# A change to a kernel

A Trainium2 kernel in Tile. Each change is traced through the code before it is run; then its result is given, and at the end why.

## The inputs

From the reference program:

~~~python
D_MODEL = 1024
BATCH = 1
SEQ = 512
DEPTH = 2
N_MEM = 256
DA_HEADS = 4
DA_HEAD_DIM = 64
DA_V_DIM = 2 * DA_HEAD_DIM
DA_WIDTH = DA_HEADS * DA_V_DIM
LRU_WIDTH = 512
LRU_BLOCKS = 8
LRU_BLOCK = LRU_WIDTH // LRU_BLOCKS
LRU_C = 8.0
CONV_WIDTH = 4
CONV_LEFT = 2
CONV_RIGHT = 1
MIX_WIDTH = DA_WIDTH + LRU_WIDTH
IN_WIDTH = 3 * DA_WIDTH + 2 * LRU_WIDTH
ROPE_THETA = 500000.0
ROPE_DIM = DA_HEAD_DIM // 4
X_HEADS = 4
X_HEAD_DIM = D_MODEL // X_HEADS
D_FF = 4 * D_MODEL
Q_BLOCK = 128
EPS = 1e-6
kernel_name = "hybrid_diffattn_rglru_memory_encoder"
_drawn_inputs = setup_inputs
def setup_inputs(seed: int = 0) -> dict:
    key = jax.random.key(seed)
    ks = iter(jax.random.split(key, 64))
    f32 = jnp.float32
    def nrm(shape, scale):
        return jax.random.normal(next(ks), shape, f32) * scale
    def gain(shape):
        return 1.0 + 0.02 * jax.random.normal(next(ks), shape, f32)
    u = jax.random.uniform(next(ks), (DEPTH, 2, LRU_WIDTH), f32, 0.9, 0.999)
    a0 = u ** (1.0 / LRU_C)
    lru_a_param = jnp.log(a0) - jnp.log1p(-a0)
    offs = jax.random.randint(next(ks), (BATCH, 1), 0, 1024, dtype=jnp.int32)
    positions = jnp.arange(SEQ, dtype=jnp.int32)[None, :] + offs
    return {
        "x": nrm((BATCH, SEQ, D_MODEL), 1.0),
        "mem": nrm((BATCH, N_MEM, D_MODEL), 1.0),
        "positions": positions,
        "g_mix": gain((DEPTH, D_MODEL)),
        "w_in": nrm((DEPTH, D_MODEL, IN_WIDTH), D_MODEL ** -0.5),
        "da_lq1": nrm((DEPTH, DA_HEAD_DIM), 0.1),
        "da_lk1": nrm((DEPTH, DA_HEAD_DIM), 0.1),
        "da_lq2": nrm((DEPTH, DA_HEAD_DIM), 0.1),
        "da_lk2": nrm((DEPTH, DA_HEAD_DIM), 0.1),
        "da_subln_g": gain((DEPTH, DA_V_DIM)),
        "lru_conv_w": nrm((DEPTH, CONV_WIDTH, LRU_WIDTH), CONV_WIDTH ** -0.5),
        "lru_conv_b": nrm((DEPTH, LRU_WIDTH), 0.01),
        "lru_w_r": nrm((DEPTH, 2, LRU_BLOCKS, LRU_BLOCK, LRU_BLOCK), LRU_BLOCK ** -0.5),
        "lru_b_r": nrm((DEPTH, 2, LRU_BLOCKS, LRU_BLOCK), 0.01),
        "lru_w_i": nrm((DEPTH, 2, LRU_BLOCKS, LRU_BLOCK, LRU_BLOCK), LRU_BLOCK ** -0.5),
        "lru_b_i": nrm((DEPTH, 2, LRU_BLOCKS, LRU_BLOCK), 0.01),
        "lru_a_param": lru_a_param,
        "lru_norm_g": gain((DEPTH, LRU_WIDTH)),
        "w_out": nrm((DEPTH, MIX_WIDTH, D_MODEL), MIX_WIDTH ** -0.5),
        "g_xq": gain((DEPTH, D_MODEL)),
        "g_mem": gain((DEPTH, D_MODEL)),
        "xa_wq": nrm((DEPTH, D_MODEL, D_MODEL), D_MODEL ** -0.5),
        "xa_wk": nrm((DEPTH, D_MODEL, D_MODEL), D_MODEL ** -0.5),
        "xa_wv": nrm((DEPTH, D_MODEL, D_MODEL), D_MODEL ** -0.5),
        "xa_wo": nrm((DEPTH, D_MODEL, D_MODEL), D_MODEL ** -0.5),
        "g_mlp": gain((DEPTH, D_MODEL)),
        "mlp_w1": nrm((DEPTH, D_MODEL, D_FF), D_MODEL ** -0.5),
        "mlp_w2": nrm((DEPTH, D_FF, D_MODEL), D_FF ** -0.5),
        "g_final": gain((D_MODEL,)),
    }
def setup_inputs(seed=0):
    import zlib
    import numpy as np
    out = dict(_drawn_inputs(seed))
    spreads = {}
    factors = {'da_lq2': 8.0,
     'da_subln_g': 4.642,
     'lru_b_r': 8.0,
     'lru_b_i': 8.0,
     'lru_norm_g': 4.228,
     'g_xq': 8.0,
     'g_mem': 8.0,
     'g_mlp': 2.695,
     'g_final': 2.751}
    for name, (base, spread) in spreads.items():
        noise = np.random.default_rng([zlib.crc32(name.encode()), seed]).standard_normal(out[name].shape)
        drawn = base * np.exp(spread * noise) if base else spread * noise
        out[name] = __import__('jax').numpy.asarray(drawn.astype(out[name].dtype))
    for name, factor in factors.items():
        out[name] = (out[name] * factor).astype(out[name].dtype)
    return out
~~~

## The kernel

This version passes the check below. Parts that the changes do not touch are left out, as marked.

~~~python
# ... lines 1 to 5 stand in the diff
from concourse import mybir
from concourse.masks import make_identity
F32 = mybir.dt.float32
F32R = mybir.dt.float32r
I32 = mybir.dt.int32
AF = mybir.ActivationFunctionType
ALU = mybir.AluOpType
AX = mybir.AxisListType
P = 128
S = 512
D = 1024
KD = D // P
NMEM = 256
DEPTH = 2
EPS = 1e-6
T_FM = 0
# ... lines 22 to 29 left out
T_G = 124
NT = 126
# ... lines 32 to 37 stand in the diff
               ("conv_b", 4), ("b_r", 8), ("b_i", 8), ("norm_g", 4), ("subln", 1),
               ("lq", 2), ("lk", 2)):
# ... lines 40 to 43 left out
P_A = P_FINAL + 8
NPAR = P_A + DEPTH * 8
# ... lines 46 to 48 left out
def _parts(v, n, bits=12):
    out = []
    for _ in range(n):
        e = math.floor(math.log2(abs(v))) - (bits - 1)
        p = round(v / 2.0 ** e) * 2.0 ** e
# ... lines 54 to 96 stand in the diff
    def split_scaled(dst_hi, dst_lo, src, sc):
        A.activation(dst_hi, src, AF.Copy, scale=sc)
# ... lines 99 to 149 stand in the diff
            self.acc, self.last, self.n = None, None, 0
        def add(self, ch, n=S):
            sq = T()
            A.activation(sq[:, :n], ch, AF.Square)
            if self.last is not None:
                if self.acc is None:
                    self.acc = self.last
                else:
                    V.tensor_tensor(self.acc[:, :n], self.acc[:, :n], self.last[:, :n], op=ALU.add)
# ... lines 159 to 176 stand in the diff
        hi, lo = R(), R()
        split_scaled(hi, lo, x[c], pc(l, gname, c))
        nrm.add(x[c])
# ... lines 180 to 187 stand in the diff
            V.tensor_scalar_mul(ang[:, :, f], pf, INV_FREQ[f])
        MAGIC = 12582912.0
# ... lines 190 to 212 left out
        V.tensor_tensor(k0, k0, tmp, op=ALU.add)
        V.tensor_scalar_mul(tmp, tmp, -1.0)
        for kk, s in ((k0, pi2[1]), (k1, c11 * pi2[2]), (k2, c22 * pi2[3]), (k0, pi2[2]),
                      (k1, c11 * pi2[3]), (k0, pi2[3])):
# ... lines 217 to 232 stand in the diff
            V.tensor_tensor(Cv[:, :, j, 0:8], cs, rb8, op=ALU.mult)
            V.tensor_copy(Cv[:, :, j, 8:16], Cv[:, :, j, 0:8])
            V.tensor_copy(Cv[:, :, j, 16:64], rb48)
            V.tensor_tensor(Sv[:, :, j, 8:16], sn, rb8, op=ALU.mult)
            V.tensor_scalar_mul(Sv[:, :, j, 0:8], Sv[:, :, j, 8:16], -1.0)
# ... lines 238 to 255 stand in the diff
        V.tensor_tensor(e, z, z, op=ALU.mult)
        V.tensor_scalar_mul(q, e, 1.0 / 17.0)
        for k in (15, 13, 11, 9, 7, 5, 3):
            V.scalar_tensor_tensor(q, q, 1.0 / k, e, op0=ALU.add, op1=ALU.mult)
# ... lines 260 to 267 stand in the diff
    SHUF = [(i + 8 if i < 8 else i - 8) if i < 16 else i for i in range(32)]
    def v_products(l, xget):
        pms = [MM(), MM(), MM(), AT()]
        for t in range(4):
            hi, lo = weight(l, T_V + t)
            for k2 in range(2):
                k = 2 * t + k2
                xh, xl = xget(k)
                wh = hi[:, k2 * S:(k2 + 1) * S]
# ... lines 277 to 285 stand in the diff
        for c in range(4):
            hi, lo = R(), R()
            split_scaled(hi, lo, pms[c], rt[:, c:c + 1])
            out.append((hi, lo))
        return out
# ... lines 291 to 297 stand in the diff
        cc = T()
        A.activation(cc, xb[:, 0:S], AF.Identity, scale=pc(l, "conv_w", c), bias=pc(l, "conv_b", c))
# ... lines 300 to 302 left out
        ch, cl = R(), R()
        split(ch, cl, cc)
        return cc, ch, cl
    def lru_pair(l, pr, conv, neg, posi):
        gh, gl = weight(l, T_G + pr)
        gs = {}
        for c2 in range(2):
            c = 2 * pr + c2
            cc, ch, cl = conv[c]
            for d in range(2):
# ... lines 313 to 323 stand in the diff
                yield
        av = {}
        for c2 in range(2):
            for d in range(2):
# ... lines 328 to 335 stand in the diff
        yield
        ys = []
        for c2 in range(2):
# ... lines 339 to 345 stand in the diff
                else:
                    V.tensor_tensor_scan(t[:, ::-1], a[:, ::-1], u[:, ::-1], 0.0,
                                         op0=ALU.mult, op1=ALU.add)
# ... lines 349 to 352 left out
    def lru_gelu(l, c, xs, rb, y):
        pm = MM()
# ... lines 355 to 361 stand in the diff
        for y in ys:
            nrm.add(y)
# ... lines 364 to 371 left out
    def qk_one(l, t, xs, Cr, Sr, scale):
        pm = MM()
# ... lines 374 to 376 left out
        V.tensor_tensor(q, pm, Cr, op=ALU.mult)
        G.tensor_tensor(sh, sh, Sr, op=ALU.mult)
        V.tensor_tensor(q, q, sh, op=ALU.add)
        hi, lo = R(), R()
        if scale is None:
            split(hi, lo, q)
        else:
            A.activation(hi, q, AF.Copy, scale=scale)
# ... lines 385 to 391 stand in the diff
        dm(out=b(m0[64:128, :]), in_=b(ql[0:64, :]))
        dm(out=b(m1[0:64, :]), in_=b(ql[64:128, :]))
        dm(out=b(m1[64:128, :]), in_=b(qh[64:128, :]))
        yield
        kh, kl = qk_one(l, T_FM + 2 * h + 1, xs, Cr, Sr, None)
        s0, s1 = R(), R()
        dm(out=b(s0[0:64, :]), in_=b(kh[0:64, :]))
        dm(out=b(s0[64:128, :]), in_=b(kh[0:64, :]))
        dm(out=b(s1[0:64, :]), in_=b(kh[64:128, :]))
# ... lines 401 to 455 stand in the diff
            h = self.h
            pth, ptl = self.pt.pop(half)
            oo = self.o[:, half * 256:(half + 1) * 256]
# ... lines 459 to 476 stand in the diff
            y = rsqrt_small(ms, 4, "dn")
            V.tensor_tensor(y, y, r1, op=ALU.mult)
# ... lines 479 to 488 left out
    def residual_fm(l, t, xs, c, order=range(KD)):
        pm = MM()
        gemm_fm(l, t, xs, pm, order)
        V.tensor_tensor(x[c], x[c], pm, op=ALU.add)
# ... lines 493 to 502 stand in the diff
        if not mem_st:
            nrm = Norm()
# ... lines 505 to 515 stand in the diff
        ms = []
        for k2 in range(4):
            hi, lo = R(), R()
# ... lines 519 to 524 left out
        for h in range(4):
            pm = MM()
# ... lines 527 to 537 left out
        pms = [[MM(), MM()], [MM(), AT()]]
        for k in range(8):
            hi, lo = weight(l, T_VX + k)
            mh, ml = ms[k]
            for c in range(2):
# ... lines 543 to 551 stand in the diff
        for c in range(2):
            row = []
# ... lines 554 to 560 left out
    def x_q(l, h, xs, rb, out):
        for i in range(2):
            pm = MM()
# ... lines 564 to 567 left out
            split(hi, lo, t)
            out.append((hi, lo))
            yield
# ... lines 571 to 577 stand in the diff
            sc = AT()
            for qq in range(2):
                qc = 2 * half + qq
                o = sc[:, qq * 256:(qq + 1) * 256]
                for i in range(2):
# ... lines 583 to 597 stand in the diff
                V.tensor_scalar_mul(e[:, qq * 256:(qq + 1) * 256], e[:, qq * 256:(qq + 1) * 256], su[:, qq:qq + 1])
            self.e[half] = e
# ... lines 600 to 611 stand in the diff
            for i in range(2):
                pm = AT()
                for m in range(2):
# ... lines 615 to 623 stand in the diff
            return out
    def mlp1(l, bk, xs, rb):
        hid = []
        for i in range(8):
            pm = MM()
# ... lines 629 to 654 left out
    for l in range(DEPTH):
        cat = [None] * 8
        heads = {}
        pms = v_products(l, first_x if l == 0 else (lambda k: xs[k]))
        rt, rb = finish_norm(nrm)
# ... lines 660 to 664 left out
        Cr, Sr = rope_tables(sn, cs, rt)
        nlam, gsub = lam_col(l)
        conv += [lru_conv(l, c, xs, rb) for c in range(1, 4)]
        heads[0] = drain(qk_head(l, 0, xs, Cr, Sr))
        ys = drain(lru_pair(l, 0, conv, neg, posi))
        heads[1] = drain(qk_head(l, 1, xs, Cr, Sr))
        ys += drain(lru_pair(l, 1, conv, neg, posi))
# ... lines 672 to 682 left out
        def fill(n=1):
# ... lines 684 to 720 left out
        rt, rb = finish_norm(nrm)
        ox = []
        qs = []
        drain(x_q(l, 0, xs, rb, qs))
# ... lines 725 to 741 left out
        rt, rb = finish_norm(nrm)
# ... lines 743 to 755 left out
            hid = nxt
    rt, rb = finish_norm(nrm)
# ... lines 758 to 764 stand in the diff
def _layout(i):
    f = {n: np.asarray(v) for n, v in i.items()}
# ... lines 767 to 773 left out
    tiles = []
    for l in range(DEPTH):
        wi = f["w_in"][l]
        q, k, v, xb, gb = (wi[:, 512 * j:512 * (j + 1)] for j in range(5))
# ... lines 778 to 784 left out
    W = np.concatenate(tiles, 0)
    def cols(v):
        return v.reshape(-1, P).T
    par = np.zeros((P, NPAR), np.float32)
    for l in range(DEPTH):
# ... lines 790 to 804 left out
        par[:, P_A + 8 * l:P_A + 8 * l + 8] = cols(f["lru_a_param"][l])
# ... lines 806 to 812 stand in the diff
    }
# ... lines 814 to 825 left out
~~~

## The check

Each version is built for the chip and then run in the instruction-level simulator with its race detector on. The run must end, and the outputs must be finite and agree with the reference within bounds. A version can fail by a data race, a semaphore race, a deadlock, NaN or inf, wrong values, a read of memory that it has not written, or a refusal by the build. The simulator fills memory that was never written with NaN and refuses most reads of bytes that still belong to an earlier tile. Tile gives a tile its slot at its first write; tiles of one tag take their slots in the order in which the code first writes them, while other ready work may be reordered; a deadlock over slots is found when the kernel is built.

## Change 1, to the kernel above

~~~diff
--- before.py
+++ after.py
@@ -1,5 +1,7 @@
+import bisect
+import heapq
 import math
-from contextlib import ExitStack
+from contextlib import ExitStack, contextmanager
 import numpy as np
 import concourse.bass as bass
 import concourse.tile as tile
@@ -32,6 +34,9 @@
 NRAW = 3
 NR = 50
 NTMP = 15
+NSM = 40
+SPLIT_AHEAD = 8.0
+LOAD_AHEAD = 20.0
 PC = {}
 _o = 0
 for _n, _w in (("g_mix", 8), ("g_xq", 8), ("g_mem", 8), ("g_mlp", 8), ("conv_w", 16),
@@ -54,43 +59,297 @@
         out.append(p)
         v -= p
     return out
+class _View:
+    def __init__(self, root, chain=(), box=None, shape=None, plain=True):
+        self.root, self.chain, self.plain = root, chain, plain
+        self.shape = list(shape)
+        self.box = box
+    def __getitem__(self, key):
+        if not isinstance(key, tuple):
+            key = (key,)
+        box, shape = list(self.box), []
+        for d, n in enumerate(self.shape):
+            k = key[d] if d < len(key) else slice(None)
+            if isinstance(k, int):
+                a, z = k, k + 1
+            else:
+                a, z, st = k.indices(n)
+                if st < 0:
+                    a, z = z + 1, a + 1
+                shape.append(z - a)
+            if self.plain and d < 2:
+                box[2 * d], box[2 * d + 1] = self.box[2 * d] + a, self.box[2 * d] + z
+        plain = self.plain and all(not isinstance(k, int) for k in key)
+        return _View(self.root, self.chain + (("__getitem__", (key,), {}),), box, shape, plain)
+    def _then(self, name, *a, shape=None, plain=False, **k):
+        return _View(self.root, self.chain + ((name, a, k),), self.box, shape or self.shape, plain)
+    def bitcast(self, dt):
+        return self._then("bitcast", dt, plain=self.plain)
+    def unsqueeze(self, d):
+        return self._then("unsqueeze", d, shape=self.shape[:d] + [1] + self.shape[d:])
+    def to_broadcast(self, shape):
+        return self._then("to_broadcast", shape, shape=list(shape))
+    def split_free(self, *dims):
+        names = [f"d{i}" for i in range(len(dims))]
+        return self._then("rearrange", f"p ({' '.join(names)}) -> p {' '.join(names)}",
+                          shape=[self.shape[0], *dims], **dict(zip(names[:-1], dims)))
+    def real(self):
+        v = self.root.tile
+        for name, a, k in self.chain:
+            v = getattr(v, name)(*a, **k)
+        return v
+class _Root:
+    def __init__(self, tag, shape, dtype, name):
+        self.tag, self.shape, self.dtype, self.name = tag, list(shape), dtype, name
+        self.log, self.left, self.tile, self.slot, self.end = [], 0, None, None, 0.0
+class _Op:
+    __slots__ = ("eng", "calls", "dur", "key", "idx", "npred", "succ", "ready", "roots", "new",
+                 "table", "start", "end", "bytes", "preds")
+class _Engine:
+    def __init__(self, plan, name):
+        self.plan, self.name = plan, name
+    def __getattr__(self, method):
+        return lambda *a, **k: self.plan.record(self.name, method, a, k)
+class Plan:
+    LAT = 0.2
+    LOOK = 0.15
+    TABLE = 1.283
+    SETS = {"Exp": "exp", "Tanh": "exp", "Sigmoid": "sig", "Sqrt": "sqrt",
+            "Gelu_apprx_tanh": "gelu", "Sin": "sin"}
+    def __init__(self, nc, tags):
+        self.nc, self.tags = nc, tags
+        self.ops, self.roots, self.cur = [], [], None
+        self.t = 0.0
+        self.lead = 0.0
+        self.run = [None, [], []]
+        self.engines = {"pe": nc.tensor, "dve": nc.vector, "act": nc.scalar, "pool": nc.gpsimd, "sp": nc.sync}
+    def engine(self, name):
+        return _Engine(self, name)
+    def tile(self, tag, shape, dtype):
+        r = _Root(tag, shape, dtype, f"{tag}_{len(self.roots)}")
+        self.roots.append(r)
+        return _View(r, (), [0, shape[0], 0, shape[1]], shape)
+    @contextmanager
+    def group(self):
+        self.cur = "open"
+        yield
+        self.cur = None
+    @contextmanager
+    def ahead(self, us):
+        old, self.lead = self.lead, us
+        yield
+        self.lead = old
+    def cost(self, eng, m, a, k):
+        out = a[0] if a else k["out"]
+        n = 1
+        for d in out.shape[1:]:
+            n *= d
+        if eng == "pe":
+            if m == "transpose":
+                return 0.115
+            f32 = a[1].root.dtype == F32
+            return 0.21 if n < 64 else n * (0.00168 if f32 else 0.000422)
+        if eng == "act":
+            t = 0.093 + n * 0.000833
+            t += 0.093 * sum(isinstance(k.get(x), _View) for x in ("scale", "bias", "accum_out"))
+            return t
+        if eng == "dve":
+            if m == "tensor_tensor_scan":
+                return 1.12
+            if m == "tensor_scalar_mul":
+                return 0.06 + n * 0.00055
+            return 0.067 + n * 0.00105
+        if eng == "pool":
+            return 0.1 + n * (0.0022 if m != "memset" else 0.001)
+        return 0.06
+    def record(self, eng, m, a, k):
+        allv = [v for v in (*a, *k.values()) if isinstance(v, _View)]
+        out = [v for v in (a[0] if a else k["out"], k.get("accum_out")) if isinstance(v, _View)]
+        op = self.cur
+        if not isinstance(op, _Op):
+            op = _Op()
+            op.eng, op.calls, op.dur, op.idx = eng, [], 0.0, len(self.ops)
+            op.succ, op.roots, op.new, op.ready, op.preds = {}, [], [], 0.0, set()
+            op.table, op.bytes = None, 0
+            op.key = self.t - self.lead
+            self.ops.append(op)
+            if self.cur == "open":
+                self.cur = op
+        assert op.eng == eng
+        op.calls.append((m, a, k))
+        c = self.cost(eng, m, a, k)
+        op.dur += c
+        if eng == "pe":
+            self.t += c
+        if m == "dma_start":
+            v = out[0] if out else k["in_"]
+            op.bytes = 4
+            for d in v.shape:
+                op.bytes *= d
+        if m == "activation":
+            op.table = self.SETS.get(str(a[2]).split(".")[-1])
+            if op.table:
+                if op.table != self.run[0]:
+                    self.run = [op.table, [], self.run[1]]
+                op.preds.update(self.run[2])
+                self.run[1].append(op)
+        for v in allv:
+            w = any(v is o for o in out)
+            r, b = v.root, v.box
+            if r not in op.roots:
+                op.roots.append(r)
+                r.left += 1
+                if not r.log:
+                    op.new.append(r)
+            for o, ob, ow in r.log:
+                if o is not op and (w or ow) and b[0] < ob[1] and ob[0] < b[1] and b[2] < ob[3] and ob[2] < b[3]:
+                    op.preds.add(o)
+            if w and b[0] <= 0 and b[2] <= 0 and b[1] >= r.shape[0] and b[3] >= r.shape[1]:
+                r.log = [e for e in r.log if e[0] is op]
+            r.log.append((op, b, w))
+    def schedule(self):
+        ops = self.ops
+        for op in ops:
+            op.preds.discard(op)
+            op.npred = len(op.preds)
+            for p in op.preds:
+                p.succ[op] = None
+        slots = {t: [0.0] * n for t, (_, n, _) in self.tags.items()}
+        waiting = {t: [] for t in self.tags}
+        for op in ops:
+            for r in op.new:
+                if r.tag in slots:
+                    heapq.heappush(waiting[r.tag], (op.key, op.idx))
+        placed = set()
+        free_at = {e: 0.0 for e in self.engines}
+        cand = {e: [] for e in self.engines}
+        bus, table = 0.0, None
+        for op in ops:
+            if op.npred == 0:
+                bisect.insort(cand[op.eng], (op.key, op.idx))
+        order, left = [], len(ops)
+        choice = {}
+        def look(e):
+            best, smin, tries = [], 1e18, 0
+            for key, idx in cand[e]:
+                op = ops[idx]
+                st = max(free_at[e], op.ready)
+                ok = True
+                need = {}
+                for r in op.new:
+                    if r.tag in slots:
+                        need[r.tag] = need.get(r.tag, 0) + 1
+                for tag, n in need.items():
+                    fr = sorted(slots[tag])[:n]
+                    st = max(st, fr[-1])
+                    w = waiting[tag]
+                    while w and w[0][1] in placed:
+                        heapq.heappop(w)
+                    if st >= 1e17:
+                        ok = False
+                    elif w and w[0][1] != idx:
+                        spare = sum(s < 1e17 for s in slots[tag]) - n
+                        if spare < self.tags[tag][2]:
+                            ok = False
+                tries += 1
+                if ok:
+                    if op.table and op.table != table:
+                        pass
+                    best.append((st, key, idx))
+                    smin = min(smin, st)
+                if tries >= 60 and best:
+                    break
+            if not best:
+                return None
+            lim = smin + self.LOOK
+            return min(((k, i, s) for s, k, i in best if s <= lim))
+        dirty = set(self.engines)
+        while left:
+            for e in dirty:
+                choice[e] = look(e)
+            dirty = set()
+            pick = min(((c[2], e) for e, c in choice.items() if c), default=None)
+            if pick is None:
+                raise RuntimeError("no instruction can be placed: " + str(
+                    {t: sum(s < 1e17 for s in v) for t, v in slots.items()}))
+            e = pick[1]
+            key, idx, st = choice[e]
+            op = ops[idx]
+            cand[e].remove((key, idx))
+            dur = op.dur
+            if op.table and op.table != table:
+                dur += self.TABLE
+                table = op.table
+            op.start = st
+            if op.bytes:
+                free_at[e] = st + dur
+                bus = max(bus, st) + op.bytes / 330e3
+                op.end = bus + 1.8
+            else:
+                free_at[e] = op.end = st + dur
+            order.append(op)
+            left -= 1
+            dirty.add(e)
+            for r in op.new:
+                placed.add(idx)
+                if r.tag in slots:
+                    s = slots[r.tag]
+                    j = min(range(len(s)), key=s.__getitem__)
+                    s[j], r.slot = 1e18, j
+            for r in op.roots:
+                r.left -= 1
+                r.end = max(r.end, op.end + self.LAT)
+                if r.left == 0 and r.tag in slots:
+                    slots[r.tag][r.slot] = r.end
+                    dirty.update(self.engines)
+            if op.new:
+                dirty.update(self.engines)
+            for s in op.succ:
+                s.npred -= 1
+                s.ready = max(s.ready, op.end + (self.LAT if s.eng != e else 0.06))
+                if s.npred == 0:
+                    bisect.insort(cand[s.eng], (s.key, s.idx))
+                    dirty.add(s.eng)
+        self.makespan = max(o.end for o in ops)
+        return order
+    def emit(self, tc, order):
+      with tc.manual_schedule():
+        for op in order:
+            for r in op.roots:
+                if r.tile is None:
+                    pool, n, _ = self.tags[r.tag] if r.tag in self.tags else (self.tags["cst"][0], 1, 0)
+                    r.tile = pool.tile(list(r.shape), r.dtype, tag=r.tag if r.tag in self.tags else r.name,
+                                       bufs=n, name=r.name)
+            for m, a, k in op.calls:
+                a = [v.real() if isinstance(v, _View) else v for v in a]
+                k = {n: v.real() if isinstance(v, _View) else v for n, v in k.items()}
+                getattr(self.engines[op.eng], m)(*a, **k)
 def trunk(tc, ctx, xT, memT, pos, W, par, outT):
     nc = tc.nc
-    V, A, G, PE = nc.vector, nc.scalar, nc.gpsimd, nc.tensor
     cst = ctx.enter_context(tc.tile_pool(name="cst", bufs=1))
-    sm = ctx.enter_context(tc.tile_pool(name="sm", bufs=4))
-    rp = ctx.enter_context(tc.tile_pool(name="rp", bufs=NR))
-    wp = ctx.enter_context(tc.tile_pool(name="wp", bufs=3))
-    tp = ctx.enter_context(tc.tile_pool(name="tp", bufs=NTMP))
-    pp = ctx.enter_context(tc.tile_pool(name="pp", bufs=4))
-    ps = ctx.enter_context(tc.tile_pool(name="ps", bufs=2, space=bass.MemoryType.PSUM))
-    cnt = [0]
-    def nm(s):
-        cnt[0] += 1
-        return f"{s}_{cnt[0]}"
-    def R(shape=(P, S)):
-        return rp.tile(list(shape), F32R, tag="r", name=nm("r"))
+    sb = ctx.enter_context(tc.tile_pool(name="sb", bufs=1))
+    ps = ctx.enter_context(tc.tile_pool(name="ps", bufs=1, space=bass.MemoryType.PSUM))
+    plan = Plan(nc, {
+        "cst": (cst, 1, 0),
+        "r": (sb, NR, 2), "t": (sb, NTMP, 2), "xb": (sb, 2, 1), "rb": (sb, 1, 0), "Cr": (sb, 1, 0), "Sr": (sb, 1, 0),
+        "wraw": (sb, NRAW, 1), "whi": (sb, 2, 1), "wlo": (sb, 2, 1), "pt": (sb, 4, 1), "s": (sb, NSM, 4),
+        "mm": (ps, 3, 1), "at": (ps, 5, 1),
+    })
+    V, A, G, PE, SP = (plan.engine(e) for e in ("dve", "act", "pool", "pe", "sp"))
+    def C(shape, dt, name):
+        return plan.tile("c_" + name, shape, dt)
+    def R():
+        return plan.tile("r", [P, S], F32R)
     def T():
-        return tp.tile([P, S], F32, tag="t", bufs=NTMP, name=nm("t"))
-    def SM(n, tag=None, bufs=4, dt=F32):
-        return sm.tile([P, n], dt, tag=tag or f"s{n}", bufs=bufs, name=nm("s"))
+        return plan.tile("t", [P, S], F32)
+    def SM(n):
+        return plan.tile("s", [P, n], F32)
     def MM():
-        return ps.tile([P, S], F32, tag="mm", bufs=3, name=nm("mm"))
+        return plan.tile("mm", [P, S], F32)
     def AT():
-        return ps.tile([P, S], F32, tag="at", bufs=5, name=nm("at"))
-    def b(ap):
-        return ap.bitcast(F32)
-    SETS = {AF.Exp: "exp", AF.Tanh: "exp", AF.Sigmoid: "sig", AF.Sqrt: "sqrt",
-            AF.Gelu_apprx_tanh: "gelu", AF.Sin: "sin"}
-    runs = [None, [], []]
-    def act(out, in_, func, **kw):
-        i = A.activation(out, in_, func, **kw).ins
-        if SETS[func] != runs[0]:
-            runs[:] = [SETS[func], [], runs[1]]
-        for name in runs[2]:
-            tc.add_manual_dep(i, name, mybir.DependencyInfo(
-                mybir.DependencyClass.NoSync, mybir.DependencyReason.DATA), reason="function sets")
-        runs[1].append(i.name)
+        return plan.tile("at", [P, S], F32)
+    def b(v):
+        return v.bitcast(F32)
     def split(dst_hi, dst_lo, src):
         A.activation(dst_hi, src, AF.Copy)
         V.tensor_tensor(dst_lo, src, b(dst_hi), op=ALU.subtract)
@@ -99,51 +358,56 @@
         V.scalar_tensor_tensor(dst_lo, src, sc, b(dst_hi), op0=ALU.mult, op1=ALU.subtract)
     pre = {}
     def raw_weight(l, t):
-        raw = wp.tile([P, 1024], F32, tag="wraw", bufs=NRAW, name=nm("wraw"))
-        nc.sync.dma_start(out=raw, in_=W[l * NT + t])
+        raw = plan.tile("wraw", [P, 1024], F32)
+        with plan.ahead(LOAD_AHEAD):
+            SP.dma_start(out=raw, in_=W[l * NT + t])
         return raw
     def weight(l, t):
         raw = pre.pop(t, None) if l == 0 else None
         if raw is None:
             raw = raw_weight(l, t)
-        hi = wp.tile([P, 1024], F32R, tag="whi", bufs=2, name=nm("whi"))
-        lo = wp.tile([P, 1024], F32R, tag="wlo", bufs=2, name=nm("wlo"))
-        split(hi, lo, raw)
+        hi = plan.tile("whi", [P, 1024], F32R)
+        lo = plan.tile("wlo", [P, 1024], F32R)
+        with plan.ahead(SPLIT_AHEAD):
+            split(hi, lo, raw)
         return hi, lo
     def gemm_fm(l, t, xs, out, order=range(KD)):
         hi, lo = weight(l, t)
         for i, k in enumerate(order):
             xh, xl = xs[k]
             wh = hi[:, k * P:(k + 1) * P]
-            PE.matmul(out, wh, xh, start=(i == 0), stop=False)
-            PE.matmul(out, wh, xl, start=False, stop=False)
-            PE.matmul(out, lo[:, k * P:(k + 1) * P], xh, start=False, stop=(i == KD - 1))
+            with plan.group():
+                PE.matmul(out, wh, xh, start=(i == 0), stop=False)
+                PE.matmul(out, wh, xl, start=False, stop=False)
+                PE.matmul(out, lo[:, k * P:(k + 1) * P], xh, start=False, stop=(i == KD - 1))
     def rsqrt_small(ms, n, tag):
-        y = SM(n, tag=tag + "y", bufs=4)
+        y = SM(n)
         V.tensor_scalar(y.bitcast(I32), ms.bitcast(I32), -0.5, 1597463007.0,
                         op0=ALU.mult, op1=ALU.add)
         for _ in range(3):
-            t = SM(n, tag=tag + "t", bufs=2)
+            t = SM(n)
             V.tensor_tensor(t, y, y, op=ALU.mult)
             V.scalar_tensor_tensor(t, t, -0.5, ms, op0=ALU.mult, op1=ALU.mult)
             V.scalar_tensor_tensor(y, t, 1.5, y, op0=ALU.add, op1=ALU.mult)
         return y
     def bcast(col, ncol, out):
-        for c in range(ncol):
+        with plan.group():
+          for c in range(ncol):
             PE.transpose(out[:, c * P:(c + 1) * P], col[:, c:c + 1].to_broadcast([P, P]), ident)
-    x = [cst.tile([P, S], F32, name=f"x{c}") for c in range(KD)]
-    prm = cst.tile([P, NPAR], F32, name="prm")
+    x = [C([P, S], F32, f"x{c}") for c in range(KD)]
+    prm = C([P, NPAR], F32, "prm")
     G.dma_start(out=prm, in_=par)
-    post = cst.tile([P, 4], I32, name="post")
+    post = C([P, 4], I32, "post")
     G.dma_start(out=post, in_=pos)
     def load_x(c):
-        nc.sync.dma_start(out=x[c], in_=xT[c * P:(c + 1) * P, :])
+        SP.dma_start(out=x[c], in_=xT[c * P:(c + 1) * P, :])
     def pc(l, name, i):
         o = l * NPL + PC[name] + i
         return prm[:, o:o + 1]
-    ident = cst.tile([P, P], F32, name="ident")
-    make_identity(nc, ident)
-    ones = cst.tile([P, P], F32, name="ones")
+    ident = C([P, P], F32, "ident")
+    ident.root.tile = cst.tile([P, P], F32, name="ident")
+    make_identity(nc, ident.root.tile)
+    ones = C([P, P], F32, "ones")
     G.memset(ones, 1.0)
     class Norm:
         def __init__(self):
@@ -159,18 +423,19 @@
             self.last = sq
         def rstd(self, width, ncol, tag):
             st = AT()
-            for c in range(ncol):
-                cs = slice(c * P, (c + 1) * P)
-                PE.matmul(st[:, c:c + 1], self.acc[:, cs], ones[:, 0:1], start=True, stop=False)
-                PE.matmul(st[:, c:c + 1], self.last[:, cs], ones[:, 0:1], start=False, stop=True)
-            ms = SM(ncol, tag=tag + "m", bufs=2)
+            with plan.group():
+                for c in range(ncol):
+                    cs = slice(c * P, (c + 1) * P)
+                    PE.matmul(st[:, c:c + 1], self.acc[:, cs], ones[:, 0:1], start=True, stop=False)
+                    PE.matmul(st[:, c:c + 1], self.last[:, cs], ones[:, 0:1], start=False, stop=True)
+            ms = SM(ncol)
             V.tensor_scalar(ms, st[:, :ncol], 1.0 / width, EPS, op0=ALU.mult, op1=ALU.add)
             return rsqrt_small(ms, ncol, tag)
     def finish_norm(nrm):
         rt = nrm.rstd(D, 4, "nx")
         bp = AT()
         bcast(rt, 4, bp)
-        rb = tp.tile([P, S], F32, tag="rb", bufs=1, name=nm("rb"))
+        rb = plan.tile("rb", [P, S], F32)
         A.activation(rb, bp, AF.Copy)
         return rt, rb
     def prep_x(l, gname, c, nrm):
@@ -180,8 +445,8 @@
         return hi, lo
     def rope_angles():
         def t(name):
-            return cst.tile([P, 4, 8], F32, name=name)
-        pf = cst.tile([P, 4], F32, name="posf")
+            return C([P, 4, 8], F32, name)
+        pf = C([P, 4], F32, "posf")
         V.tensor_copy(pf, post)
         ang = t("ang")
         for f in range(8):
@@ -217,16 +482,16 @@
             fma(r, kk, -s, r)
         V.tensor_scalar(r, r, 3.1415925, -3.1415925, op0=ALU.min, op1=ALU.max)
         sn, hf, cs = t("rsin"), t("rhalf"), t("rcos")
-        act(sn, r, AF.Sin)
-        act(hf, r, AF.Sin, scale=0.5)
+        A.activation(sn, r, AF.Sin)
+        A.activation(hf, r, AF.Sin, scale=0.5)
         V.tensor_tensor(cs, hf, hf, op=ALU.mult)
         V.tensor_scalar(cs, cs, -2.0, 1.0, op0=ALU.mult, op1=ALU.add)
         return sn, cs
     def rope_tables(sn, cs, rt):
         Ct, St = T(), T()
         G.memset(St, 0.0)
-        Cv = Ct.rearrange("p (c j d) -> p c j d", c=4, j=2)
-        Sv = St.rearrange("p (c j d) -> p c j d", c=4, j=2)
+        Cv = Ct.split_free(4, 2, 64)
+        Sv = St.split_free(4, 2, 64)
         rb8 = rt.unsqueeze(2).to_broadcast([P, 4, 8])
         rb48 = rt.unsqueeze(2).to_broadcast([P, 4, 48])
         for j in range(2):
@@ -238,18 +503,19 @@
         out = []
         for src, tag in ((Ct, "Cr"), (St, "Sr")):
             p_ = AT()
-            for c in range(4):
-                PE.transpose(p_[:, c * P:(c + 1) * P], src[:, c * P:(c + 1) * P], ident)
-            dst = tp.tile([P, S], F32, tag=tag, bufs=1, name=nm(tag))
+            with plan.group():
+                for c in range(4):
+                    PE.transpose(p_[:, c * P:(c + 1) * P], src[:, c * P:(c + 1) * P], ident)
+            dst = plan.tile(tag, [P, S], F32)
             A.activation(dst, p_, AF.Copy)
             out.append(dst)
         return out
     def decay_scales():
         n = DEPTH * 8
         ap = prm[:, P_A:P_A + n]
-        e, d, z, q, m = (cst.tile([P, n], F32, name=f"dec{i}") for i in range(5))
+        e, d, z, q, m = (C([P, n], F32, f"dec{i}") for i in range(5))
         A.activation(e, ap, AF.Abs)
-        act(e, e, AF.Exp, scale=-1.0)
+        A.activation(e, e, AF.Exp, scale=-1.0)
         V.tensor_scalar(d, e, 2.0, None, op0=ALU.add)
         V.reciprocal(d, d)
         V.tensor_tensor(z, e, d, op=ALU.mult)
@@ -260,8 +526,8 @@
         V.scalar_tensor_tensor(q, q, 1.0, z, op0=ALU.add, op1=ALU.mult)
         V.tensor_scalar(m, ap, -1.0, 0.0, op0=ALU.mult, op1=ALU.max)
         V.scalar_tensor_tensor(q, q, 2.0, m, op0=ALU.mult, op1=ALU.add)
-        neg = cst.tile([P, n], F32, name="dneg")
-        posi = cst.tile([P, n], F32, name="dpos")
+        neg = C([P, n], F32, "dneg")
+        posi = C([P, n], F32, "dpos")
         V.tensor_scalar_mul(neg, q, -8.0)
         V.tensor_scalar_mul(posi, q, 8.0)
         return neg, posi
@@ -277,9 +543,10 @@
                 wl = lo[:, k2 * S:(k2 + 1) * S]
                 for c in range(4):
                     a_ = xh[:, c * P:(c + 1) * P]
-                    PE.matmul(pms[c], a_, wh, start=(k == 0), stop=False)
-                    PE.matmul(pms[c], a_, wl, start=False, stop=False)
-                    PE.matmul(pms[c], xl[:, c * P:(c + 1) * P], wh, start=False, stop=(k == 7))
+                    with plan.group():
+                        PE.matmul(pms[c], a_, wh, start=(k == 0), stop=False)
+                        PE.matmul(pms[c], a_, wl, start=False, stop=False)
+                        PE.matmul(pms[c], xl[:, c * P:(c + 1) * P], wh, start=False, stop=(k == 7))
         return pms
     def v_finish(pms, rt):
         out = []
@@ -291,7 +558,7 @@
     def lru_conv(l, c, xs, rb):
         pm = MM()
         gemm_fm(l, T_FM + 8 + c, xs, pm)
-        xb = tp.tile([P, S + 4], F32, tag="xb", bufs=2, name=nm("xb"))
+        xb = plan.tile("xb", [P, S + 4], F32)
         G.memset(xb[:, 0:2], 0.0)
         G.memset(xb[:, S + 2:S + 4], 0.0)
         V.tensor_tensor(xb[:, 2:S + 2], pm, rb, op=ALU.mult)
@@ -313,11 +580,12 @@
                 for q in range(2):
                     pm = MM()
                     o = (4 * c2 + 2 * d + q) * P
-                    PE.matmul(pm, gh[:, o:o + P], ch, start=True, stop=False)
-                    PE.matmul(pm, gh[:, o:o + P], cl, start=False, stop=False)
-                    PE.matmul(pm, gl[:, o:o + P], ch, start=False, stop=True)
+                    with plan.group():
+                        PE.matmul(pm, gh[:, o:o + P], ch, start=True, stop=False)
+                        PE.matmul(pm, gh[:, o:o + P], cl, start=False, stop=False)
+                        PE.matmul(pm, gl[:, o:o + P], ch, start=False, stop=True)
                     t = T()
-                    act(t, pm, AF.Sigmoid, bias=pc(l, "b_i" if q else "b_r", d * 4 + c))
+                    A.activation(t, pm, AF.Sigmoid, bias=pc(l, "b_i" if q else "b_r", d * 4 + c))
                     if q:
                         G.tensor_tensor(t, cc, t, op=ALU.mult)
                     gs[c2, d, q] = t
@@ -328,8 +596,8 @@
                 r = gs[c2, d, 0]
                 col = l * 8 + d * 4 + 2 * pr + c2
                 a, a2 = T(), T()
-                act(a, r, AF.Exp, scale=neg[:, col:col + 1])
-                act(r, r, AF.Tanh, scale=posi[:, col:col + 1])
+                A.activation(a, r, AF.Exp, scale=neg[:, col:col + 1])
+                A.activation(r, r, AF.Tanh, scale=posi[:, col:col + 1])
                 A.activation(a2, a, AF.Square)
                 V.scalar_tensor_tensor(r, a2, 1.0, r, op0=ALU.add, op1=ALU.mult)
                 av[c2, d] = a
@@ -339,7 +607,7 @@
             res = []
             for d in range(2):
                 u, t, a = gs[c2, d, 1], gs[c2, d, 0], av[c2, d]
-                act(t, t, AF.Sqrt)
+                A.activation(t, t, AF.Sqrt)
                 V.tensor_tensor(u, u, t, op=ALU.mult)
                 if d == 0:
                     V.tensor_tensor_scan(t, a, u, 0.0, op0=ALU.mult, op1=ALU.add)
@@ -355,7 +623,7 @@
         gemm_fm(l, T_FM + 12 + c, xs, pm)
         t = T()
         V.tensor_tensor(t, pm, rb, op=ALU.mult)
-        act(t, t, AF.Gelu_apprx_tanh)
+        A.activation(t, t, AF.Gelu_apprx_tanh)
         V.tensor_tensor(y, y, t, op=ALU.mult)
     def lru_norm(l, ys, cat):
         nrm = Norm()
@@ -385,7 +653,7 @@
             V.scalar_tensor_tensor(lo, q, scale, b(hi), op0=ALU.mult, op1=ALU.subtract)
         return hi, lo
     def qk_head(l, h, xs, Cr, Sr):
-        dm = G.dma_start
+        dm = SP.dma_start
         qh, ql = qk_one(l, T_FM + 2 * h, xs, Cr, Sr, 0.125)
         m0, m1 = R(), R()
         dm(out=b(m0[0:64, :]), in_=b(qh[0:64, :]))
@@ -401,55 +669,58 @@
         dm(out=b(s1[64:128, :]), in_=b(kh[64:128, :]))
         return m0, m1, s0, s1, kl
     def lam_col(l):
-        pr = SM(2, tag="lamp")
+        pr = SM(2)
         V.tensor_tensor(pr, prm[:, l * NPL + PC["lq"]:l * NPL + PC["lq"] + 2],
                         prm[:, l * NPL + PC["lk"]:l * NPL + PC["lk"] + 2], op=ALU.mult)
         st = AT()
         PE.matmul(st[:, 0:2], ones, pr, start=True, stop=True)
-        e = SM(2, tag="lame")
-        act(e, st[:, 0:2], AF.Exp)
+        e = SM(2)
+        A.activation(e, st[:, 0:2], AF.Exp)
         li = 0.8 - 0.6 * float(np.exp(-0.3 * l))
-        nl = cst.tile([P, 1], F32, name=f"nlam{l}")
+        nl = C([P, 1], F32, f"nlam{l}")
         V.scalar_tensor_tensor(nl, e[:, 1:2], -li, e[:, 0:1], op0=ALU.add, op1=ALU.subtract)
-        g = cst.tile([P, 1], F32, name=f"sublng{l}")
+        g = C([P, 1], F32, f"sublng{l}")
         V.tensor_scalar_mul(g, pc(l, "subln", 0), 1.0 - li)
         return nl, g
     class Head:
         def __init__(self, h, ops, vt, nlam, gsub):
             self.h, self.ops, self.vt, self.nlam, self.gsub = h, ops, vt, nlam, gsub
-            self.sums = SM(8, tag="dsum", bufs=3)
+            self.r1 = SM(4)
             self.pr, self.pt, self.o = {}, {}, None
         def scores(self, qc):
             m0, m1, s0, s1, kl = self.ops
-            sums = self.sums
+            sums = SM(2)
             es = []
             for j in range(2):
                 m_, s_ = (m0, s0) if j == 0 else (m1, s1)
                 sc = AT()
                 mq = m_[:, qc * P:(qc + 1) * P]
-                PE.matmul(sc, mq, s_, start=True, stop=False)
-                PE.matmul(sc, m_[64 * j:64 * j + 64, qc * P:(qc + 1) * P],
-                          kl[64 * j:64 * j + 64, :], start=False, stop=True)
-                nmx = SM(1, tag="nmx", bufs=6)
+                with plan.group():
+                    PE.matmul(sc, mq, s_, start=True, stop=False)
+                    PE.matmul(sc, m_[64 * j:64 * j + 64, qc * P:(qc + 1) * P],
+                              kl[64 * j:64 * j + 64, :], start=False, stop=True)
+                nmx = SM(1)
                 V.tensor_reduce(nmx, sc, axis=AX.X, op=ALU.max, negate=True)
                 e = T()
-                act(e, sc, AF.Exp, bias=nmx, accum_out=sums[:, 2 * qc + j:2 * qc + j + 1])
+                A.activation(e, sc, AF.Exp, bias=nmx, accum_out=sums[:, j:j + 1])
                 es.append(e)
-            rc = SM(1, tag="drc", bufs=6)
-            V.reciprocal(rc, sums[:, 2 * qc + 1:2 * qc + 2])
-            V.scalar_tensor_tensor(rc, rc, sums[:, 2 * qc:2 * qc + 1], self.nlam, op0=ALU.mult, op1=ALU.mult)
+            rc = SM(1)
+            V.reciprocal(rc, sums[:, 1:2])
+            V.scalar_tensor_tensor(rc, rc, sums[:, 0:1], self.nlam, op0=ALU.mult, op1=ALU.mult)
             V.scalar_tensor_tensor(es[0], es[1], rc, es[0], op0=ALU.mult, op1=ALU.add)
+            V.reciprocal(self.r1[:, qc:qc + 1], sums[:, 0:1])
             self.pr[qc] = es[0]
         def turn(self, qc):
             half, qq = divmod(qc, 2)
             if qq == 0:
-                self.pt[half] = [pp.tile([P, 2, 4, P], F32R, tag="pt", bufs=4, name=nm("pt")) for _ in range(2)]
+                self.pt[half] = [plan.tile("pt", [P, 2, 4, P], F32R) for _ in range(2)]
             pth, ptl = self.pt[half]
             pr = self.pr.pop(qc)
             tr = AT()
-            for kc in range(4):
-                PE.transpose(tr[:, kc * P:(kc + 1) * P], pr[:, kc * P:(kc + 1) * P], ident)
-            split(pth[:, qq], ptl[:, qq], tr.rearrange("p (k q) -> p k q", k=4))
+            with plan.group():
+                for kc in range(4):
+                    PE.transpose(tr[:, kc * P:(kc + 1) * P], pr[:, kc * P:(kc + 1) * P], ident)
+            split(pth[:, qq], ptl[:, qq], tr.split_free(4, P))
         def pv(self, half):
             if self.o is None:
                 self.o = AT()
@@ -459,18 +730,19 @@
             for kc in range(4):
                 vh, vl = self.vt[kc]
                 vh_, vl_ = vh[:, h * P:(h + 1) * P], vl[:, h * P:(h + 1) * P]
-                PE.matmul(oo, vh_, pth[:, :, kc, :], start=(kc == 0), stop=False)
-                PE.matmul(oo, vh_, ptl[:, :, kc, :], start=False, stop=False)
-                PE.matmul(oo, vl_, pth[:, :, kc, :], start=False, stop=(kc == 3))
+                with plan.group():
+                    PE.matmul(oo, vh_, pth[:, :, kc, :], start=(kc == 0), stop=False)
+                    PE.matmul(oo, vh_, ptl[:, :, kc, :], start=False, stop=False)
+                    PE.matmul(oo, vl_, pth[:, :, kc, :], start=False, stop=(kc == 3))
         def norm(self):
-            r1 = SM(4, tag="dr1", bufs=2)
-            V.reciprocal(r1, self.sums.rearrange("p (q j) -> p q j", j=2)[:, :, 0])
+            r1 = self.r1
             sq = T()
             A.activation(sq, self.o, AF.Square)
             st = AT()
-            for c in range(4):
-                PE.matmul(st[:, c:c + 1], sq[:, c * P:(c + 1) * P], ones[:, 0:1], start=True, stop=True)
-            ms = SM(4, tag="dms", bufs=2)
+            with plan.group():
+                for c in range(4):
+                    PE.matmul(st[:, c:c + 1], sq[:, c * P:(c + 1) * P], ones[:, 0:1], start=True, stop=True)
+            ms = SM(4)
             V.tensor_tensor(ms, st[:, 0:4], r1, op=ALU.mult)
             V.scalar_tensor_tensor(ms, ms, 1.0 / P, r1, op0=ALU.mult, op1=ALU.mult)
             V.tensor_scalar(ms, ms, EPS, None, op0=ALU.add)
@@ -493,10 +765,11 @@
     def mem_load():
         out = []
         for i in range(2):
-            m = wp.tile([P, 4, 256], F32, tag="wraw", bufs=NRAW, name=nm("mem"))
-            nc.sync.dma_start(out=m, in_=memT[:, 4 * i:4 * i + 4, :])
+            m = plan.tile("wraw", [P, 1024], F32)
+            with plan.ahead(LOAD_AHEAD):
+                SP.dma_start(out=m, in_=memT[:, 1024 * i:1024 * (i + 1)])
             out.append(m)
-        return [out[k // 4][:, k % 4, :] for k in range(8)]
+        return [out[k // 4][:, 256 * (k % 4):256 * (k % 4 + 1)] for k in range(8)]
     mem_st = []
     def mem_kv(l, res):
         mc = mem_load()
@@ -505,11 +778,11 @@
             for k in range(8):
                 nrm.add(mc[k], 256)
             rt = nrm.rstd(D, 2, "nm")
-            rtk = cst.tile([P, 2], F32, name="rstdm")
+            rtk = C([P, 2], F32, "rstdm")
             V.tensor_copy(rtk, rt)
             bp = AT()
             bcast(rt, 2, bp)
-            rb = cst.tile([P, 256], F32, name="rstdmb")
+            rb = C([P, 256], F32, "rstdmb")
             A.activation(rb, bp[:, :256], AF.Copy)
             mem_st.extend([rtk, rb])
         rtk, rb = mem_st
@@ -543,9 +816,10 @@
                 for n in range(2):
                     wh, wl = hi[:, n * S:(n + 1) * S], lo[:, n * S:(n + 1) * S]
                     a_ = mh[:, c * P:(c + 1) * P]
-                    PE.matmul(pms[c][n], a_, wh, start=(k == 0), stop=False)
-                    PE.matmul(pms[c][n], a_, wl, start=False, stop=False)
-                    PE.matmul(pms[c][n], ml[:, c * P:(c + 1) * P], wh, start=False, stop=(k == 7))
+                    with plan.group():
+                        PE.matmul(pms[c][n], a_, wh, start=(k == 0), stop=False)
+                        PE.matmul(pms[c][n], a_, wl, start=False, stop=False)
+                        PE.matmul(pms[c][n], ml[:, c * P:(c + 1) * P], wh, start=False, stop=(k == 7))
             if k < 7:
                 yield
         vx = []
@@ -571,7 +845,7 @@
     class XHead:
         def __init__(self, h, q, kx, vx):
             self.h, self.q, self.kx, self.vx = h, q, kx, vx
-            self.pt = [pp.tile([P, 2, S], F32R, tag="pt", bufs=4, name=nm("xpt")) for _ in range(2)]
+            self.pt = [plan.tile("pt", [P, 2, S], F32R) for _ in range(2)]
             self.e = {}
         def scores(self, half):
             kh, kl = self.kx[self.h]
@@ -583,15 +857,16 @@
                     qh, ql = self.q[i]
                     qh, ql = qh[:, qc * P:(qc + 1) * P], ql[:, qc * P:(qc + 1) * P]
                     k_h, k_l = kh[:, i * 256:(i + 1) * 256], kl[:, i * 256:(i + 1) * 256]
-                    PE.matmul(o, qh, k_h, start=(i == 0), stop=False)
-                    PE.matmul(o, qh, k_l, start=False, stop=False)
-                    PE.matmul(o, ql, k_h, start=False, stop=(i == 1))
-            nmx = SM(2, tag="xnm", bufs=3)
-            V.tensor_reduce(nmx, sc.rearrange("p (q k) -> p q k", q=2), axis=AX.X, op=ALU.max, negate=True)
+                    with plan.group():
+                        PE.matmul(o, qh, k_h, start=(i == 0), stop=False)
+                        PE.matmul(o, qh, k_l, start=False, stop=False)
+                        PE.matmul(o, ql, k_h, start=False, stop=(i == 1))
+            nmx = SM(2)
+            V.tensor_reduce(nmx, sc.split_free(2, 256), axis=AX.X, op=ALU.max, negate=True)
             e = T()
-            su = SM(2, tag="xsu", bufs=3)
+            su = SM(2)
             for qq in range(2):
-                act(e[:, qq * 256:(qq + 1) * 256], sc[:, qq * 256:(qq + 1) * 256], AF.Exp,
+                A.activation(e[:, qq * 256:(qq + 1) * 256], sc[:, qq * 256:(qq + 1) * 256], AF.Exp,
                              bias=nmx[:, qq:qq + 1], accum_out=su[:, qq:qq + 1])
             V.reciprocal(su, su)
             for qq in range(2):
@@ -600,12 +875,13 @@
         def turn(self, half):
             e = self.e.pop(half)
             tr = AT()
-            for qq in range(2):
+            with plan.group():
+              for qq in range(2):
                 for m in range(2):
                     PE.transpose(tr[:, m * 256 + qq * P:m * 256 + (qq + 1) * P],
                                  e[:, qq * 256 + m * P:qq * 256 + (m + 1) * P], ident)
             hs = slice(half * 256, (half + 1) * 256)
-            split(self.pt[0][:, :, hs], self.pt[1][:, :, hs], tr.rearrange("p (m q) -> p m q", m=2))
+            split(self.pt[0][:, :, hs], self.pt[1][:, :, hs], tr.split_free(2, 256))
         def pv(self):
             pth, ptl = self.pt
             out = []
@@ -615,9 +891,10 @@
                     col = self.h * 256 + i * P
                     vh, vl = self.vx[m][col // S]
                     vh, vl = vh[:, col % S:col % S + P], vl[:, col % S:col % S + P]
-                    PE.matmul(pm, vh, pth[:, m], start=(m == 0), stop=False)
-                    PE.matmul(pm, vh, ptl[:, m], start=False, stop=False)
-                    PE.matmul(pm, vl, pth[:, m], start=False, stop=(m == 1))
+                    with plan.group():
+                        PE.matmul(pm, vh, pth[:, m], start=(m == 0), stop=False)
+                        PE.matmul(pm, vh, ptl[:, m], start=False, stop=False)
+                        PE.matmul(pm, vl, pth[:, m], start=False, stop=(m == 1))
                 hi, lo = R(), R()
                 split(hi, lo, pm)
                 out.append((hi, lo))
@@ -758,7 +1035,9 @@
     for c in range(KD):
         o = T()
         V.scalar_tensor_tensor(o, x[c], prm[:, P_FINAL + c:P_FINAL + c + 1], rb, op0=ALU.mult, op1=ALU.mult)
-        nc.sync.dma_start(out=outT[c * P:(c + 1) * P, :], in_=o)
+        SP.dma_start(out=outT[c * P:(c + 1) * P, :], in_=o)
+    order = plan.schedule()
+    plan.emit(tc, order)
 def _fm(w):
     k, m = w.shape
     return w.reshape(k // P, P, m // P, P).transpose(2, 1, 0, 3).reshape(m // P, P, -1)
@@ -806,7 +1085,7 @@
     par[:, P_FINAL:P_FINAL + 8] = cols(f["g_final"])
     return {
         "in_xT": f["x"].reshape(S, D).T,
-        "in_memT": f["mem"].reshape(NMEM, KD, P).transpose(2, 1, 0),
+        "in_memT": f["mem"].reshape(NMEM, KD, P).transpose(2, 1, 0).reshape(P, KD * NMEM),
         "in_pos": f["positions"].reshape(4, P).T,
         "in_W": W,
         "in_par": par,
~~~

### Trace

1. Hunks in diff order.
   - Imports `bisect`, `heapq` and `contextmanager`; adds `NSM = 40` and two lead times.
   - Adds `_View`, `_Root`, `_Op`, `_Engine` and `Plan`: operations are recorded, ordered by `schedule`, and written out by `emit` under `tc.manual_schedule()`.
   - Pools become `cst`, `sb` and `ps`. Tags: `r` 50, `t` 15, `xb` 2, `rb`/`Cr`/`Sr` 1, `wraw` 3, `whi`/`wlo` 2, `pt` 4, `s` 40, `mm` 3, `at` 5.
   - `act` and its manual dependencies become `op.table` and `op.preds`.
   - Matmul triples and transposes become `plan.group()` operations.
   - `rearrange` becomes `split_free`; small tiles lose their separate tags.
   - `qk_head` DMAs move from Pool to SP.
   - `Head` takes `r1` and a two-column `sums` per query block.
   - `in_memT` becomes two-dimensional, `[P, 2048]`.
   - The end adds `plan.schedule()` and `plan.emit(tc, order)`.

2. Space. `r`, `t`, `xb`, `rb`, `Cr`, `Sr`, the weight tags and `pt` keep their counts and sizes. The old small tags, `nmx` 6, `drc` 6, `dsum` 3, the `nx`/`dn`/`nm` families and others, are replaced by 40 slots. The printed old tags alone come to about 50 slots of the same 32-byte size, so small tiles do not grow. PSUM is 3 + 5 = 8 banks, as before. No space fault follows.

3. Are views turned back into the right operands? `t[:, ::-1]` gives `indices(512)` = (511, -1, -1), and `a, z = z + 1, a + 1` makes 0 and 512, so its box is right. `split_free(4, 2, 64)` builds `p (d0 d1 d2) -> p d0 d1 d2` with d0=4, d1=2, matching the old pattern. `pth[:, qq]` gets the box [0,128,qq,qq+1]; `[:, :, kc, :]` gets the whole box, which only adds edges. Closed.

4. Does clearing the log lose an edge? `r.log = [e for e in r.log if e[0] is op]` runs only when a write's box covers the root. That write has just taken every overlapping entry as a predecessor, and every later access overlaps its full box, so order passes through it. A partial write through `Cv` or `Sv` is treated as full, which is conservative. Closed.

5. New arithmetic. `mem_load` takes columns `1024*i` to `1024*(i+1)`, four chunks of 256, and `reshape(P, KD * NMEM)` stores chunk k at column 256k. The slice `256*(k%4)` is therefore the same chunk. In `Head`, `sums[:, 0:1]` and `sums[:, 1:2]` are filled by the two `accum_out` views, which `record` counts as writes. `r1[:, qc:qc+1]` takes the reciprocal of the j=0 sum, as the old strided view did. The values agree.

6. `ident` gets its real tile before planning, and `emit` skips roots whose `tile` is set. Its plan tag `c_ident` is not in `slots`, so no slot is counted. `make_identity` writes the tile before any planned read. Closed.

7. The function-set edges: when the set changes, `self.run = [op.table, [], self.run[1]]`, and each table operation takes the whole previous run as predecessors. This is the old rule. Recorded edges always point to earlier operations, so data edges alone cannot form a cycle.

8. Slots. Which operation asks for a slot? Only one for which `if not r.log: op.new.append(r)` holds at record time. `look` builds `need` from `op.new` alone, and `schedule` marks a slot busy only for `op.new`. Can another operation on the same root be placed before it? Only if nothing orders it behind the first operation. The edge test requires overlapping boxes.

9. Test on `xb`, two slots, in `lru_conv`:
   `G.memset(xb[:, 0:2], 0.0)` has box columns 0 to 2.
   `G.memset(xb[:, S + 2:S + 4], 0.0)` has columns 514 to 516.
   The overlap needs `514 < 2`, which is false, so the second memset gets no predecessor. It reads nothing else, its `npred` is 0, and its `op.new` is empty. It is a Pool candidate from time 0 and is always `ok`.

10. First trips. `lru_conv` runs for c = 0..3 in each of two layers, giving xb0 to xb7 in order. (The c = 0 call lies in left-out lines, but the loop `range(1, 4)` alone gives six tiles.) At time 0 Pool holds the two parameter DMAs, `ones`, the `St` memsets and the xb memsets.
    - xb0 first memset: head of the waiting heap, takes slot 0. Its second memset follows.
    - xb1 first memset: head, takes slot 1. Both slots are now 1e18.
    - xb2 first memset: `fr[-1]` is 1e18, so `ok = False`.
    - xb2 second memset: `need` is empty, so it is placed at once.
    - The second memsets of xb3 and later go the same way, each costing about 0.1 µs.

11. Could keys hold them back? Keys only choose among candidates whose start lies within `LOOK = 0.15` of the earliest. Blocked first memsets are excluded, and an idle Pool picks whatever remains. Could xb0 be free by then? Its later accesses wait for `rb`, whose norm sums all eight x chunks. These are 2 MiB on the modelled 330 GB/s bus, above 6 µs, plus completion time. The Pool candidates are exhausted within a few µs. So second memsets of later tiles stand in `order` before xb0 is released, and those of layer 1 stand before the first memsets of xb2 and xb3.

12. What does `emit` make of this? It creates a tile at the first operation that names it, and that operation is its first write. xb2 therefore asks for a real slot at its second memset, while xb0 and xb1 still have reads later in the list. The plan counted no slot there.

13. Does a wait rescue it? Suppose the build lets xb2 and xb3 wait for xb0 and xb1. The second memset of xb4 then needs the slot of xb2 or xb3, which is released after that tile's convolution reads, hence after its first memset. That first memset comes later on Pool, behind the waiting xb4 memset. `emit` writes the list under `tc.manual_schedule()`, so Pool cannot pass it. The cycle is xb4 memset, release of xb2, xb2's first memset, xb4 memset. If the build refuses to reach forward for a slot, it reports a deadlock at the xb2 write. Neither reading ends.

14. The same gap elsewhere. `m0[64:128, :]` against `m0[0:64, :]`, the qq=1 group of `XHead.scores`, and the second half of `Head.pv` can all pass the operation that carries `op.new` when slots run short. These depend on timing; the xb case rests on the modelled times of step 11.

15. SP DMAs: operands are SBUF halves with equal partition counts and plain copies, legal on that queue. No separate fault.

16. Weighing. Boxes, values, space and function-set order hold. The certain fault is the second `xb` memset, which has neither a predecessor nor a slot request, so more than two `xb` tiles are opened at the head of the Pool order. `schedule` itself might also stop with no placeable instruction, which belongs to the same class. The forecast is a deadlock over `xb` slots, found when the kernel is built.

Verdict before the run: it deadlocks (chance of passing: 6 in 100).

### Result

The version deadlocked.

~~~text
DeadlockException: Deadlock detected!
Tile xb_116_107 (needed by I-108, InstMemset from kernel.py::326) is waiting for a slot of tag 'xb' of pool 'sb' (bufs=2); all of that tag's slots are held by xb_108_104, xb_72_99.
Tile wraw_105_249 (needed by I-250, InstDMACopy from kernel.py::326) is waiting for a slot of tag 'wraw' of pool 'sb' (bufs=3); all of that tag's slots are held by wraw_14_77, wraw_43_143, wraw_69_149.
If the tiles on a line above must be live at the same time, raise bufs= for their tag or give some of them another tag.
  line 1101, in kernel: with tile.TileContext(nc) as tc, ExitStack() as ctx:
~~~

## Trying a fix

Steps 9 to 12 found it: `xb_116_107` is the third `xb` tile, opened by I-108 while `xb_108_104` and `xb_72_99` hold both slots; `wraw_105_249` is likely a knock-on. Every access needs an edge to its tile's opener; step 14's PSUM halves also need bank-wide order.

~~~diff
--- before.py
+++ after.py
@@ -197,4 +197,6 @@
             w = any(v is o for o in out)
             r, b = v.root, v.box
+            if r.tag in ("mm", "at"):
+                b = [0, r.shape[0], 0, r.shape[1]]
             if r not in op.roots:
                 op.roots.append(r)
@@ -202,4 +204,6 @@
                 if not r.log:
                     op.new.append(r)
+                    r.first = op
+                op.preds.add(r.first)
             for o, ob, ow in r.log:
                 if o is not op and (w or ow) and b[0] < ob[1] and ob[0] < b[1] and b[2] < ob[3] and ob[2] < b[3]:
~~~

Each tile's slot-counted operation now precedes its others, so `emit` cannot open an uncounted tile. The Trainium skill's PSUM page says that `first_mm` clears a whole bank's bits; whole boxes for `mm` and `at` keep `XHead.scores` from starting its second half inside the first sum. Edges point backwards and self-edges are discarded, so no cycle arises; no space is added. The risks are a stalled plan or a hidden fault in left-out lines; passing is likelier. Chance of passing: 73 in 100.

The patched version passed the check.

The run confirms the diagnosis and the combined patch (not run on a chip). The patch cures the fault: `r.first` ties every later operation to the one that reserves the slot. It gives up some freedom in the plan, since the second halves of tiles such as `m0` now wait for the first. Whole boxes for `mm` and `at` add no edge on an `xb` tile, and they were never tested alone, so their need is not proven. That the `wraw` line is a knock-on stays likely.

## Why change 1 failed

The rule comes from the check above: Tile gives a tile its slot at its first write. A plan that counts slots itself must therefore count a tile's slot at whichever operation it places first on that tile. Here the request is fixed to one operation, so every other operation on the tile must be ordered behind it.

Before the change no such count existed. Tile ordered the work itself, and it first writes the tiles of one tag in the order in which the code writes them, so a later tile's second memset could not go ahead of an earlier tile's first write.

On a chip. The build stops while the instructions are being ordered, so no program exists and nothing reaches a chip.

The trace in hindsight. The forecast of a deadlock was right. Steps 8 and 9 decided it, and both hold: the request sits on the first recorded operation, and nothing holds the second memset behind it.

The message confirms the blocked `xb` memset and settles the doubt of step 13 about whether a wait rescues it; it stops at the write of xb2, so that step's first case, in which xb2 gets a slot by waiting and xb4 blocks, did not occur, and the cycle itself is not shown. Step 11 takes its 6 µs from the printed bus model but does not count how long the Pool candidates last, and step 10's c = 0 call lies in left-out lines, as that step says. Step 14's other places stand in the patched version too, protected by `op.preds.add(r.first)`. The message also names `wraw`, which the trace did not foresee.

To carry over. When a kernel plans its own order and slots, check that the slot is counted at the operation placed first on the tile, for example because every other operation on it depends on the one carrying the slot request, above all where the first writes cover disjoint parts of the tile.
